# A change to a kernel

A Trainium2 kernel in raw Bass. Each change is traced through the code before it is run; then its result is given, and at the end why.

## The inputs

From the reference program:

~~~python
D_MODEL = 1024
BATCH = 1
SEQ = 256
DEPTH = 2
HEAD_DIM = 64
N_HEADS = D_MODEL // HEAD_DIM
N_HEADS_MOBA = N_HEADS // 2
N_HEADS_DIL = N_HEADS - N_HEADS_MOBA
D_MOBA = N_HEADS_MOBA * HEAD_DIM
D_DIL = N_HEADS_DIL * HEAD_DIM
D_FF = 4 * D_MODEL
MOBA_BLOCK = 256
MOBA_TOPK = 3
MOBA_Q_BLOCK = 32
DILATED_CONFIGS = ((128, 1), (512, 4), (2048, 16))
DIL_Q_BLOCK = 64
ROPE_THETA = 10000.0
NORM_EPS = 1e-6
NEG_INF = -1e30
kernel_name = "hymba_moba_dilated_hybrid"
_drawn_inputs = setup_inputs
def setup_inputs(seed: int = 0) -> dict:
    key = jax.random.key(seed)
    ks = jax.random.split(key, 10)
    f32 = jnp.float32
    return {
        "x": jax.random.normal(ks[0], (BATCH, SEQ, D_MODEL), f32),
        "attn_norm": 1.0 + 0.02 * jax.random.normal(ks[1], (DEPTH, D_MODEL), f32),
        "w_in": jax.random.normal(ks[2], (DEPTH, D_MODEL, 3 * D_MODEL), f32) * D_MODEL ** -0.5,
        "moba_out_norm": 1.0 + 0.02 * jax.random.normal(ks[3], (DEPTH, D_MOBA), f32),
        "dil_out_norm": 1.0 + 0.02 * jax.random.normal(ks[4], (DEPTH, D_DIL), f32),
        "w_out": jax.random.normal(ks[5], (DEPTH, D_MODEL, D_MODEL), f32) * (2 * D_MODEL) ** -0.5,
        "mlp_norm": 1.0 + 0.02 * jax.random.normal(ks[6], (DEPTH, D_MODEL), f32),
        "w_up": jax.random.normal(ks[7], (DEPTH, D_MODEL, D_FF), f32) * D_MODEL ** -0.5,
        "w_down": jax.random.normal(ks[8], (DEPTH, D_FF, D_MODEL), f32) * D_FF ** -0.5,
        "final_norm": 1.0 + 0.02 * jax.random.normal(ks[9], (D_MODEL,), f32),
    }
def setup_inputs(seed=0):
    import zlib
    import numpy as np
    out = dict(_drawn_inputs(seed))
    spreads = {}
    factors = {}
    for name, (base, spread) in spreads.items():
        noise = np.random.default_rng([zlib.crc32(name.encode()), seed]).standard_normal(out[name].shape)
        drawn = base * np.exp(spread * noise) if base else spread * noise
        out[name] = __import__('jax').numpy.asarray(drawn.astype(out[name].dtype))
    for name, factor in factors.items():
        out[name] = (out[name] * factor).astype(out[name].dtype)
    return out
~~~

## The kernel

This version passes the check below. Parts that the changes do not touch are left out, as marked.

~~~python
import math
import numpy as np
import concourse.bass as bass
from concourse import mybir
from contextlib import ExitStack
F32 = mybir.dt.float32
F32R = mybir.dt.float32r
BF16 = mybir.dt.bfloat16
ALU = mybir.AluOpType
ACT = mybir.ActivationFunctionType
P = 128
D_MODEL = 1024
SEQ = 256
DEPTH = 2
HEAD_DIM = 64
HALF = HEAD_DIM // 2
N_HEADS = D_MODEL // HEAD_DIM
SET_HEADS = N_HEADS // 2
D_SET = SET_HEADS * HEAD_DIM
D_FF = 4 * D_MODEL
SCALE = HEAD_DIM ** -0.5
DILATED_CONFIGS = ((128, 1), (512, 4), (2048, 16))
ROPE_THETA = 10000.0
NORM_EPS = 1e-6
NEG_INF = -1e30
TOK = SEQ // P
KT = D_MODEL // P
BANK = 512
CHUNK = 2048
UNIT = CHUNK // 2
RING = 4
UNITS_HELD = 2 * RING
GROUPS = 3 * D_MODEL // BANK
IN_CHUNKS = 2 * GROUPS
OUT_CHUNKS = D_MODEL * D_MODEL // (P * CHUNK)
ATT_UNITS = 2 * (IN_CHUNKS + OUT_CHUNKS)
UPS = D_FF // BANK * 2
CHUNKS = IN_CHUNKS + OUT_CHUNKS + 2 * UPS
UNITS = 2 * CHUNKS
FIRST_UP = IN_CHUNKS + OUT_CHUNKS
WARM_UP = 8
HI_AHEAD = 6
LO_AHEAD = 4
VISITS = CHUNKS // RING
MLP_TURNS = (UPS - 2) // 2
SPLIT_TURNS = MLP_TURNS - 1
GROUP_COLUMNS = [3, 4, 5, 0, 1, 2]
ROPE_GROUPS = {0: 0, 1: 1, 3: 2, 4: 3}
V_GROUPS = {2: 0, 5: 1}
QK_STEPS = [19, 21, 23, 25, 29, 31, 33, 35, 43, 44, 45, 46, 48, 49, 50, 51]
QK_AT = {s: h for h, s in enumerate(QK_STEPS)}
NORM_AT = {s + 1: h for s, h in QK_AT.items()}
PT_AT = {s + 3 + h // 12: h for s, h in QK_AT.items()}
PV_AT = {29: (0, 1), 42: (2, 3), 50: (4, 5), 56: (6, 7)}
QUADS_AT = {19: 0, 29: 4, 42: 8, 48: 12}
SQUARES_LATE = {30: (0, 1), 43: (2, 3), 51: (4, 5), 57: (6, 7)}
LAST_PAIR = {p: pairs[-1] for pairs in PV_AT.values() for p in pairs}
CROSS_AT = [{36: ((4, 0),), 40: ((4, 1),)},
            {8: ((0, 0), (0, 1)), 13: ((1, 0),), 16: ((1, 1),), 36: ((4, 0),), 40: ((4, 1),)}]
SUM_AT = [{36: (4, 0), 40: (4, 1)},
          {8: (0, 0), 9: (0, 1), 14: (1, 0), 16: (1, 1), 36: (4, 0), 40: (4, 1)}]
APART = {(l, *half): n for n, (l, half) in enumerate((l, half) for l in range(DEPTH) for half in SUM_AT[l].values())}
ROPE_ROW = 9
ROPE_AT = {10: (0, 0), 12: (0, 1), 14: (1, 0), 18: (1, 1), 28: (3, 0), 32: (3, 1), 37: (4, 0), 41: (4, 1)}
V_AT = {8 * g + 4 * t + 4: (g, t) for g in V_GROUPS for t in range(TOK)}
TAIL = 56
STAT_D = 47
X_AT = {TAIL + n: n for n in range(2 * TOK)}
PAIRS = N_HEADS // 2
SET_PAIRS = PAIRS // 2
SET_ADDS = SET_PAIRS - 1
HI_LATE = {28: 3, 30: 2}
HI_AT = {s + HI_LATE.get(s, int(s % 8 in (0, 4))): s // 2 + HI_AHEAD for s in range(0, 2 * ATT_UNITS, 2)}
TR_X, TR_M, TRS = 0, KT, 2 * KT
ST_X, ST_D, ST_A, ST_M, STATS = 0, 1, 2, 3, 4
def hybrid_kernel(nc, x_d, w_in, w_out, w_up, w_down, final_g, gain_rows_d, ident_d, masks_d, rope_d,
                  out_d):
    ctx = ExitStack()
    with ctx:
        def sb(name, shape, dt=F32):
            return ctx.enter_context(nc.sbuf_tensor(name, [P, *shape], dt))
        def sem(name):
            return ctx.enter_context(nc.semaphore(name))
        raw = sb("raw", [RING, CHUNK])
        w_hi = sb("w_hi", [RING, CHUNK], F32R)
        w_lo = sb("w_lo", [RING, CHUNK], F32R)
        x = sb("x", [TOK, D_MODEL])
        xt = sb("xt", [KT, 2, SEQ], F32R)
        ot_hi = sb("ot_hi", [KT, SEQ], F32R)
        ot_lo = sb("ot_lo", [KT, SEQ], F32R)
        squares = sb("squares", [TOK, D_MODEL], BF16)
# ... lines 92 to 104 left out
        h_hi = ot_hi[:, 0:4, :].rearrange("p (b j) t -> p b j t", b=2)
        h_lo = ot_lo[:, 0:4, :].rearrange("p (b j) t -> p b j t", b=2)
# ... lines 107 to 113 left out
        gain_rows = ctx.enter_context(nc.sbuf_tensor("gain_rows", [n_gains, P], F32))
# ... lines 115 to 119 left out
        sums = sb("sums", [STATS, TOK])
        means = sb("means", [STATS, TOK])
        rstd = sb("rstd", [STATS, TOK])
        powers = sb("powers", [2, TOK])
        ones = sb("ones", [1])
        psum = ctx.enter_context(nc.psum_tensor("psum", [P, 8, BANK], F32))
        banks = [psum[:, n, :] for n in range(8)]
        t_bank, o_bank, row_bank = banks[6], banks[7], banks[7]
        acc_d = [[banks[0], banks[3]], [banks[1], banks[2]]]
# ... lines 129 to 152 left out
        weights_used = sem("weights_used")
        half_done = sem("half_done")
        x_updated = sem("x_updated")
        x_mid = sem("x_mid")
# ... lines 157 to 160 left out
        summed = sem("summed")
        mean_done = sem("mean_done")
# ... lines 163 to 171 left out
        scored = sem("scored")
        masked = sem("masked")
        exp_done = sem("exp_done")
        inv_done = sem("inv_done")
        normed = sem("normed")
        p_turned = sem("p_turned")
        p_copied = sem("p_copied")
        pv_done = sem("pv_done")
        o_hi_done = sem("o_hi_done")
        o_split = sem("o_split")
        o_squared = sem("o_squared")
        o_sums_added = sem("o_sums_added")
        o_summed = sem("o_summed")
        acc_a_done = sem("acc_a_done")
        acc_mlp_done = sem("acc_mlp_done")
        cross_copied = sem("cross_copied")
        up_summed = sem("up_summed")
        h_done = sem("h_done")
        h_hi_done = sem("h_hi_done")
        h_split = sem("h_split")
        x_gained = sem("x_gained")
        final_by_dve = sem("final_by_dve")
        final_by_act = sem("final_by_act")
        out_written = sem("out_written")
        block = ctx.enter_context(nc.Block())
        x_v = x_d[0].rearrange("(t p) n -> p t n", p=P)
        in_v = w_in.rearrange("l (k p) n -> l p k n", p=P)
        out_v = w_out.rearrange("l (k p) n -> l p k n", p=P)
        up_v = w_up.rearrange("l (k p) n -> l p k n", p=P)
        down_v = w_down.rearrange("l (k p) n -> l p k n", p=P)
        def used(l, u):
            return l * UNITS + u + (1 + UNITS_HELD)
        def group_bank(g, t):
            return banks[3 * t]
        def qk_banks(g, hg):
            first = 2 * hg + 4 * int(g == 1)
            return psum[:, first:first + 2, :]
        def qk_half(l, g, hg):
            return l * 8 + 2 * ROPE_GROUPS[g] + hg
        def as_loaded(part):
            return part.rearrange("p (n i c) -> p n i c", i=2, c=HALF)
        def halves_apart(unit):
            return unit.rearrange("p (i n c) -> p n i c", i=2, c=HALF)
        def tile_apart(w, k):
            part = slice(k // 2 % 2 * UNIT, (k // 2 % 2 + 1) * UNIT)
            return halves_apart(w[:, k // 4, part])[:, k % 2 * SET_HEADS:(k % 2 + 1) * SET_HEADS, :, :]
        def turns_heads(c):
            return isinstance(c, int) and c < IN_CHUNKS and c // 2 in ROPE_GROUPS
        def score_bank(h):
            return banks[(1, 2, 4, 5)[h % 4]]
        def half_group(l, g):
            return l * (GROUPS - 1) + g
        def turned_tile(x_or_m, k):
            return x_or_m[k % 4][:, k // 4 * SEQ:(k // 4 + 1) * SEQ]
        def o_tile(p):
            return o_bank[:, p % 2 * SEQ:(p % 2 + 1) * SEQ]
        def o_gain(p):
            column = p + (2 * KT + SET_PAIRS if p < SET_PAIRS else 2 * KT - SET_PAIRS)
            return gains[:, column:column + 1]
        def visit(l, c):
            return l * (16 * VISITS) + 16 * (c // RING + 1)
        def wait_all(eng, constant, *others):
            values = [eng.compute_val(value) for _, value in others]
            eng.wait_ge(*constant)
            for (other, _), value in zip(others, values):
                eng.wait_ge(other, value)
        @block.sync
        def _(sp):
            sp.dma_start(x[:, :, 0:SEQ], x_v[:, :, 0:SEQ]).then_inc(x_loaded[0], 16)
            sp.dma_start(x[:, :, SEQ:BANK], x_v[:, :, SEQ:BANK]).then_inc(x_loaded[1], 16)
            def load(l, c, slot, src, k, after_first=False):
                pool_too = [(first_lo_half, l)] if after_first and l > 0 else []
                wait_all(sp, (split_done, UNITS_HELD), (split_done, l * UNITS + c * 2 + 2), *pool_too)
                sp.dma_start(raw[:, slot, :].rearrange("p (k n) -> p k n", k=k), src)\
                    .then_inc(raw_ready[slot], 16)
            def at(view, l):
                return view[bass.ds(l, 1)].rearrange("a p k n -> p (a k) n")
            for l in range(DEPTH):
                cols = slice(GROUP_COLUMNS[0] * BANK, (GROUP_COLUMNS[0] + 1) * BANK)
                if l == 0:
                    for k in range(2, 4):
                        part = slice(k * BANK, (k + 1) * BANK)
                        sp.dma_start(raw[:, 0, part].rearrange("p (k n) -> p k n", k=1),
                                     at(in_v[:, :, k:k + 1, cols], l)).then_inc((tile_loaded[2], raw_ready[0])[k - 2], 16)
                    sp.dma_start(x[:, :, BANK:D_MODEL], x_v[:, :, BANK:D_MODEL]).then_inc(x_loaded[2], 16)
                    for half in range(2):
                        k = 4 + 2 * half
# ... lines 259 to 261 left out
                else:
                    wait_all(sp, (split_done, UNITS_HELD), (split_done, l * UNITS + 2))
                    sp.dma_start(raw[:, 0, 0:BANK].rearrange("p (k n) -> p k n", k=1),
                                 at(in_v[:, :, 0:1, cols], l)).then_inc(first_ready[0], 16)
                    sp.dma_start(raw[:, 0, BANK:UNIT].rearrange("p (k n) -> p k n", k=1),
                                 at(in_v[:, :, 1:2, cols], l)).then_inc(first_ready[1], 16)
                    sp.dma_start(raw[:, 0, UNIT:CHUNK].rearrange("p (k n) -> p k n", k=2),
                                 at(in_v[:, :, 2:4, cols], l)).then_inc(raw_ready[0], 16)
                for c in range(2 if l == 0 else 1, IN_CHUNKS):
                    cols = GROUP_COLUMNS[c // 2] * BANK
# ... lines 272 to 280 left out
                def load_up(l, c, i, slot):
                    src = up_v[bass.ds(l, 1), :, :, bass.ds(i * SEQ, SEQ)]
                    load(l, c, slot, src.rearrange("a p k n -> p (a k) n"), KT)
                def load_down(l, c, i, slot):
                    src = down_v[bass.ds(l, 1), :, bass.ds(i * 2, 2), :]
                    load(l, c, slot, src.rearrange("a p k n -> p (a k) n"), 2)
# ... lines 287 to 298 left out
            def store(t, n):
                cols = slice(n * BANK, (n + 1) * BANK)
                sp.dma_start(out_d[0][t * P:(t + 1) * P, cols], x[:, t, cols]).then_inc(out_written, 16)
            sp.wait_ge(final_by_act, 1)
            store(0, 1)
# ... lines 304 to 309 left out
        def _(pool):
# ... lines 311 to 314 left out
            pool.affine_select(ident[:, :], ones[:, :].broadcast_to([P, P]), [[-1, P]], ALU.is_equal, 0.0,
                               base=0, channel_multiplier=1).then_inc(ident_made, 1)
            def inverse_rms(l, n, width=D_MODEL):
                if n in (ST_X, ST_M):
                    wait_all(pool, (powers_set, 3), (summed, l * 2 + int(n == ST_M) + 2))
                    pool.tensor_scalar(means[:, n, :], sums[:, n, :], 1.0 / width, NORM_EPS,
                                       ALU.mult, ALU.add).then_inc(mean_done, 1)
                pool.wait_ge(mean_done, l * STATS + n + 1)
                pool.tensor_tensor(rstd[:, n, :], means[:, n, :], powers[:, int(n == ST_M), :],
                                   ALU.pow).then_inc(rstd_done, 1)
            def rope_sum(l, g, hg):
                j = ROPE_GROUPS[g]
                pool.wait_ge(rope_terms, qk_half(l, g, hg) + 1)
                if l > 0 or j > 1:
                    pool.wait_ge(scored, l * N_HEADS + (4 * hg + 4 if j > 1 else 4 * hg + 4 - SET_HEADS))
                dst = (q_t, k_t)[j % 2][:, hg, :, :]
                a, b = (r[:, hg, :].rearrange("p (i t) -> p i t", i=2) for r in (rope_a, rope_b))
                pool.tensor_tensor(dst[:, 0, :], a[:, 0, :], b[:, 1, :], ALU.subtract)
                pool.tensor_tensor(dst[:, 1, :], a[:, 1, :], b[:, 0, :], ALU.add).then_inc(rope_done, 1)
            def add_squares(l, p):
                st, n = divmod(p, SET_PAIRS)
                pool.wait_ge(o_squared, l * PAIRS + p + 1)
                before = (l * 2 + st) * SET_ADDS + n - 1
                if before > 0:
                    pool.wait_ge(o_sums_added, before)
                if n == 1 and before > 0:
                    pool.wait_ge(o_summed, l * 2 + st)
                pool.tensor_tensor(o_sum[:, :], o_sq[:, 0, :] if n == 1 else o_sum[:, :], o_sq[:, n % 2, :],
                                   ALU.add).then_inc(o_sums_added, 1)
            for l in range(DEPTH):
                if l > 0:
# ... lines 346 to 369 left out
        def _(act):
# ... lines 371 to 380 left out
            def hi(l, c, slot, half, seen=None):
                if seen is not None:
                    act.wait_ge(raw_ready[slot], seen)
                act.wait_ge(weights_used, l * UNITS + c * 2 + (half + 1))
                part = slice(half * UNIT, (half + 1) * UNIT)
                dst, src = w_hi[:, slot, part], raw[:, slot, part]
                if turns_heads(c):
                    dst, src = halves_apart(dst), as_loaded(src)
                act.copy(dst, src).then_inc(hi_done, 1)
            def turned_to_hi(l, n, tile, dst, gain):
                act.wait_ge(turned, l * TRS + n + 1)
                if n == TR_X:
                    act.wait_ge(gains_done, l + 1)
                act.activation(dst, tile, ACT.Copy, scale=gains[:, gain:gain + 1]).then_inc(turned_hi, 1)
            def o_square(l, p):
                added = (l * 2 + p // SET_PAIRS) * SET_ADDS + (p % SET_PAIRS // 2)
                if added > 0:
                    act.wait_ge(o_sums_added, added)
                act.activation(o_sq[:, p % 2, :], o_tile(p), ACT.Square).then_inc(o_squared, 1)
            def o_to_hi(l, p):
                act.activation(ot_hi[:, p, :], o_tile(p), ACT.Copy, scale=o_gain(p)).then_inc(o_hi_done, 1)
            def square_sums(l, n):
                act.wait_ge(summed, l * 2 + int(n == ST_M) + 1)
                for t in range(TOK):
                    last = act.activation(squares[:, t, :], x[:, t, :], ACT.Square,
                                          accum_out=sums[:, n, t:t + 1])
                last.then_inc(summed, 1)
            for l in range(DEPTH):
                def x_to_hi(l, k):
                    turned_to_hi(l, TR_X + k, turned_tile(x_banks, k), xt[:, k, 0, :], k)
                def tile_to_hi(k, loaded):
                    act.wait_ge(*loaded)
                    part = slice(k % 4 * BANK, (k % 4 + 1) * BANK)
                    act.copy(tile_apart(w_hi, k), as_loaded(raw[:, k // 4, part]))\
                        .then_inc(hi_done if k % 2 else tile_hi, 1)
                if l == 0:
                    act.wait_ge(weights_used, UNITS_HELD)
                    for k in range(4):
                        tile_to_hi(k, (*[(sem_, 16) for sem_ in tile_loaded], (raw_ready[0], 16))[k])
# ... lines 420 to 426 left out
                else:
                    act.wait_ge(weights_used, l * UNITS + 1)
                    act.wait_ge(first_ready[0], l * 16)
                    act.copy(tile_apart(w_hi, 0), as_loaded(raw[:, 0, 0:BANK])).then_inc(first_hi, 1)
                    act.wait_ge(first_ready[1], l * 16)
                    act.copy(tile_apart(w_hi, 1), as_loaded(raw[:, 0, BANK:UNIT])).then_inc(hi_done, 1)
                    for k in range(4):
                        x_to_hi(l, k)
# ... lines 435 to 440 left out
                for s in range(2 * ATT_UNITS):
                    if s in V_AT:
# ... lines 443 to 445 left out
                        else:
                            act.wait_ge(weights_used, used(l, 4 * g + 3))
                        act.wait_ge(rstd_done, l * STATS + ST_X + 1)
                        act.activation(v[:, V_GROUPS[g], t, :], group_bank(g, t)[:, :], ACT.Copy,
                                       scale=rstd[:, ST_X, t:t + 1]).then_inc(v_done, 1)
                    for g, hg in CROSS_AT[l].get(s, ()):
                        if g > 0 and hg == 0:
                            act.wait_ge(half_done, half_group(l, g))
                        else:
                            act.wait_ge(weights_used, used(l, 4 * g + 3))
                        act.wait_ge(rope_terms, qk_half(l, g, hg) - 1)
                        act.copy(qk_raw[:, hg, :, :], qk_banks(g, hg)[:, :, SEQ:2 * SEQ]).then_inc(cross_kept, 1)
# ... lines 458 to 488 left out
                def h_to_hi(l, i, b, c_up):
                    act.wait_ge(weights_used, used(l, c_up * 2 + 1))
                    act.copy(up_cross[:, :, :], up_banks[b][:, :, SEQ:2 * SEQ]).then_inc(cross_copied, 1)
                    act.wait_ge(h_done, l * UPS + i + 1)
                    act.wait_ge(weights_used, used(l, i * 4 + (2 * (FIRST_UP - 2) + 1)))
                    act.copy(h_hi[:, b, :, :], up_sq[:, :, :]).then_inc(h_hi_done, 1)
                def hi_chunk(l, c, slot, seen):
                    for half in range(2):
                        hi(l, c, slot, half, seen if half == 0 else None)
                hi_chunk(l, FIRST_UP + 2, (FIRST_UP + 2) % RING, visit(l, FIRST_UP + 2))
                h_to_hi(l, 0, 0, FIRST_UP)
                for c in (FIRST_UP + 3, FIRST_UP + 4):
                    hi_chunk(l, c, c % RING, visit(l, c))
                with act.Fori(0, SPLIT_TURNS) as j:
                    for b in range(2):
                        h_to_hi(l, j * 2 + (1 + b), (1 + b) % 2, j * 4 + (FIRST_UP + 1 + 2 * b))
                        for c in (FIRST_UP + 5 + 2 * b, FIRST_UP + 6 + 2 * b):
                            hi_chunk(l, j * 4 + c, c % RING, visit(l, c) + j * 16)
                h_to_hi(l, UPS - 3, 1, CHUNKS - 7)
                for c in (CHUNKS - 3, CHUNKS - 2):
                    hi_chunk(l, c, c % RING, visit(l, c))
                h_to_hi(l, UPS - 2, 0, CHUNKS - 5)
                hi_chunk(l, CHUNKS - 1, (CHUNKS - 1) % RING, visit(l, CHUNKS - 1))
                h_to_hi(l, UPS - 1, 1, CHUNKS - 3)
            for t in range(TOK):
                for n in range(2):
                    act.wait_ge(x_updated, 2 * TOK * DEPTH + 2 * t + n + 1)
                    act.wait_ge(summed, DEPTH * 2 + 2 * t + n + 1)
                    act.activation(squares[:, t, n * BANK:(n + 1) * BANK],
                                   x[:, t, n * BANK:(n + 1) * BANK], ACT.Square,
                                   scale=D_MODEL ** -0.5, accum_out=sums[:, n, t:t + 1]).then_inc(summed, 1)
            for t in range(TOK):
                act.wait_ge(rstd_done, DEPTH * STATS + t + 1)
                act.wait_ge(x_gained, t + 1)
                act.activation(x[:, t, BANK:D_MODEL], rope_a[:, t, :], ACT.Copy,
                               scale=rstd[:, ST_X, t:t + 1]).then_inc(final_by_act, 1)
            act.wait_ge(final_by_act, 2)
            act.dma_start(out_d[0][P:SEQ, BANK:D_MODEL], x[:, 1, BANK:D_MODEL]).then_inc(out_written, 16)
        @block.vector
        def _(dve):
            dve.sem_inc(split_done, UNITS_HELD)
            dve.sem_inc(x_updated, 2 * TOK)
            def lo(l, c, slot, half):
                dve.wait_ge(hi_done, l * UNITS + c * 2 + (half + 1))
                part = slice(half * UNIT, (half + 1) * UNIT)
                lo_t, src, hi_t = w_lo[:, slot, part], raw[:, slot, part], w_hi[:, slot, part].bitcast(F32)
                if turns_heads(c):
                    lo_t, src, hi_t = halves_apart(lo_t), as_loaded(src), halves_apart(hi_t)
                dve.tensor_tensor(lo_t, src, hi_t, ALU.subtract).then_inc(split_done, 1)
            def turned_to_lo(l, n, tile, hi_t, lo_t, gain, left):
                dve.wait_ge(turned_hi, l * TRS + left + 1)
                dve.scalar_tensor_tensor(out=lo_t, in0=tile, scalar=gains[:, gain:gain + 1],
                                         in1=hi_t.bitcast(F32), op0=ALU.mult, op1=ALU.subtract)\
                    .then_inc(turned_lo, 1)
            def x_to_lo(l, tr, tiles, k, gain0):
                turned_to_lo(l, tr + k, turned_tile(tiles, k), xt[:, k, 0, :], xt[:, k, 1, :], gain0 + k, tr + k)
            def o_to_lo(l, p):
                dve.wait_ge(o_hi_done, l * PAIRS + LAST_PAIR[p] + 1)
                dve.scalar_tensor_tensor(out=ot_lo[:, p, :], in0=o_tile(p), scalar=o_gain(p),
                                         in1=ot_hi[:, p, :].bitcast(F32), op0=ALU.mult, op1=ALU.subtract)\
                    .then_inc(o_split, 1)
            def o_mean(l, n, stat):
                dve.wait_ge(o_summed, l * 2 + int(n == ST_A) + 1)
                dve.tensor_scalar(means[:, n, :], stat, 1.0 / D_SET, NORM_EPS, ALU.mult, ALU.add)\
                    .then_inc(mean_done, 1)
            def norm(l, h):
                dve.wait_ge(exp_done, l * N_HEADS + h + 3)
                dve.reciprocal(row_inv[:, :, h:h + 1], row_sum[:, :, h:h + 1]).then_inc(inv_done, 1)
                dve.wait_ge(inv_done, l * N_HEADS + h + 1)
                for t in range(TOK):
                    part = probs[:, h % 4, 0:P] if t == 0 else probs[:, h % 4, P:3 * P]
                    last = dve.tensor_scalar(part, part, row_inv[:, t, h:h + 1], None, ALU.mult)
                last.then_inc(normed, 1)
            def add_to_x(bank, t, n, stat, done):
                part = x[:, t, n * BANK:(n + 1) * BANK]
                dve.scalar_tensor_tensor(out=part, in0=bank[:, :], scalar=rstd[:, stat, t:t + 1], in1=part,
                                         op0=ALU.mult, op1=ALU.add).then_inc(done, 1)
            def scale_rope(l):
                wait_all(dve, (rope_loaded, 16), (row_turned, l + 1))
                if l > 0:
                    dve.wait_ge(rope_terms, l * 8)
                dve.tensor_tensor(rope_r[:, :, :], rope_tab[:, :, :],
                                  row_bank[:, 0:SEQ].unsqueeze(1).broadcast_to([P, 2, SEQ]), ALU.mult)\
                    .then_inc(rope_scaled, 1)
            def add_cross(l, g, hg):
                dve.wait_ge(cross_kept, APART[l, g, hg] + 1)
                dve.tensor_tensor(qk_raw[:, hg, :, :], qk_banks(g, hg)[:, :, 0:SEQ], qk_raw[:, hg, :, :], ALU.add)\
                    .then_inc(acc_summed, 1)
            def rope_products(l, g, hg):
# ... lines 578 to 584 left out
                else:
                    early = hg == 0 and g > 0
                    dve.wait_ge(*((half_done, half_group(l, g)) if early else (weights_used, used(l, 4 * g + 3))))
                    if g == 3:
                        raw_qk = group_bank(g, hg)[:, :].rearrange("p (i t) -> p i t", i=2)
# ... lines 590 to 593 left out
                dve.tensor_tensor(a, raw_qk, cos, ALU.mult)
                dve.tensor_tensor(b, raw_qk, sin, ALU.mult).then_inc(rope_terms, 1)
            def first_lo(l):
                dve.wait_ge(first_hi, l)
                dve.tensor_tensor(tile_apart(w_lo, 0), as_loaded(raw[:, 0, 0:BANK]),
                                  tile_apart(w_hi, 0).bitcast(F32), ALU.subtract).then_inc(split_done, 1)
            dve.memset(squares[:, 1, 0:BANK], 1.0).then_inc(ones_set, 1)
            dve.wait_ge(gains_turned, 1)
            dve.tensor_copy(gains[:, :], banks[7][:, 0:layer_gains]).then_inc(gains_done, 1)
            def keep_gains():
                dve.tensor_copy(gains_all[:, 0:n_gains], banks[7][:, 0:n_gains])
                dve.tensor_copy(gains_all[:, n_gains:n_gains + layer_gains], banks[7][:, 0:layer_gains])\
                    .then_inc(gains_kept, 1)
            for l in range(DEPTH):
                def tile_to_lo(k):
                    dve.wait_ge(*((hi_done, k // 2 + 1) if k % 2 else (tile_hi, k // 2 + 1)))
                    part = slice(k % 4 * BANK, (k % 4 + 1) * BANK)
                    dve.tensor_tensor(tile_apart(w_lo, k), as_loaded(raw[:, k // 4, part]),
                                      tile_apart(w_hi, k).bitcast(F32), ALU.subtract)\
                        .then_inc(split_done if k % 2 else tile_split, 1)
                def x_lo(k):
                    x_to_lo(l, TR_X, x_banks, k, 0)
# ... lines 616 to 634 left out
                for s in range(2 * ATT_UNITS):
# ... lines 636 to 663 left out
                    if s in X_AT:
                        n, t = divmod(X_AT[s], TOK)
                        if X_AT[s] == 0:
                            dve.wait_ge(weights_used, used(l, 2 * IN_CHUNKS + 3))
                            dve.wait_ge(rstd_done, l * STATS + ST_D + 1)
                        add_to_x(acc_d[t][n], t, n, ST_D, x_d_added)
                o_mean(l, ST_A, stat)
                dve.wait_ge(rstd_done, l * STATS + ST_A + 1)
                dve.wait_ge(x_d_added, l * 4 + 4)
                for n in range(2):
                    for t in range(TOK):
                        if (n, t) == (1, 1):
                            for k in range(3):
                                x_to_lo(l, TR_M, m_banks, k, KT)
                            dve.wait_ge(weights_used, used(l, ATT_UNITS - 1))
                        else:
                            dve.wait_ge(acc_a_done, l * 3 + 2 * n + t + 1)
# ... lines 681 to 689 left out
                def square_relu(l, i, b):
                    dve.wait_ge(cross_copied, l * UPS + i + 1)
                    dve.tensor_tensor(up_cross[:, :, :], up_banks[b][:, :, 0:SEQ], up_cross[:, :, :], ALU.add)\
                        .then_inc(up_summed, 1)
                    dve.wait_ge(up_summed, l * UPS + i + 1)
                    dve.scalar_tensor_tensor(out=up_sq[:, :, :], in0=up_cross[:, :, :], scalar=0.0,
                                             in1=up_cross[:, :, :], op0=ALU.max, op1=ALU.mult).then_inc(h_done, 1)
                def h_to_lo(l, i, b):
                    dve.wait_ge(h_hi_done, l * UPS + i + 1)
                    dve.tensor_tensor(h_lo[:, b, :, :], up_sq[:, :, :],
                                      h_hi[:, b, :, :].bitcast(F32), ALU.subtract).then_inc(h_split, 1)
                def lo_chunk(l, c, slot):
                    for half in range(2):
                        lo(l, c, slot, half)
                def slice_and_split(l, i, b, c, slot):
                    square_relu(l, i, b)
                    lo(l, c, slot, 0)
                    h_to_lo(l, i, b)
                    lo(l, c, slot, 1)
# ... lines 709 to 714 left out
                        c = FIRST_UP + 5 + 2 * b
                        slice_and_split(l, j * 2 + (1 + b), (1 + b) % 2, j * 4 + c, c % RING)
                        lo_chunk(l, j * 4 + (c + 1), (c + 1) % RING)
                slice_and_split(l, UPS - 3, 1, CHUNKS - 3, (CHUNKS - 3) % RING)
                lo_chunk(l, CHUNKS - 2, (CHUNKS - 2) % RING)
                slice_and_split(l, UPS - 2, 0, CHUNKS - 1, (CHUNKS - 1) % RING)
                square_relu(l, UPS - 1, 1)
                h_to_lo(l, UPS - 1, 1)
                if l + 1 < DEPTH:
                    first_lo(l + 1)
                dve.wait_ge(rstd_done, l * STATS + ST_M + 1)
                if l + 1 < DEPTH:
                    for n in range(2):
                        for t in range(TOK):
                            if (n, t) == (1, 1):
                                for k in range(4):
                                    x_to_lo(l + 1, TR_X, x_banks, k, 0)
                                dve.wait_ge(weights_used, used(l, UNITS - 1))
                            else:
                                dve.wait_ge(acc_mlp_done, l * 3 + 2 * n + t + 1)
                            add_to_x(acc_d[t][n], t, n, ST_M, x_updated)
            def last_update(t, n):
                l = DEPTH - 1
                if (t, n) == (1, 1):
                    dve.wait_ge(weights_used, used(l, UNITS - 1))
                else:
                    dve.wait_ge(acc_mlp_done, l * 3 + 2 * t + n + 1)
                add_to_x(acc_d[t][n], t, n, ST_M, x_updated)
            def final_mean(t):
                dve.wait_ge(summed, DEPTH * 2 + 2 * t + 3)
                dve.scalar_tensor_tensor(out=means[:, ST_X, t:t + 1], in0=sums[:, 0, t:t + 1], scalar=NORM_EPS,
                                         in1=sums[:, 1, t:t + 1], op0=ALU.add, op1=ALU.add)\
                    .then_inc(mean_done, 1)
            def gain_only(t):
                dve.wait_ge(x_updated, 2 * TOK * DEPTH + 2 * t + 2)
                dve.tensor_tensor(rope_a[:, t, :], x[:, t, BANK:D_MODEL], final_gain[:, BANK:D_MODEL], ALU.mult)\
                    .then_inc(x_gained, 1)
            def gain_and_norm(t):
                dve.wait_ge(rstd_done, DEPTH * STATS + t + 1)
                dve.scalar_tensor_tensor(out=x[:, t, 0:BANK], in0=x[:, t, 0:BANK], scalar=rstd[:, ST_X, t:t + 1],
                                         in1=final_gain[:, 0:BANK], op0=ALU.mult, op1=ALU.mult)\
                    .then_inc(final_by_dve, 1)
            last_update(0, 0)
            last_update(0, 1)
            dve.wait_ge(final_gain_loaded, 16)
            gain_only(0)
            last_update(1, 0)
            final_mean(0)
            last_update(1, 1)
            gain_only(1)
            final_mean(1)
            gain_and_norm(0)
            gain_and_norm(1)
        @block.tensor
        def _(pe):
            pe.sem_inc(weights_used, UNITS_HELD)
            pe.sem_inc(p_turned, 4)
            pe.sem_inc(pv_done, 4)
            pe.wait_ge(ones_set, 1)
            def warm_up(n):
                for _ in range(n):
                    pe.matmul(banks[6][:, :], squares[:, 1, 0:P], squares[:, 1, 0:BANK], start=True, stop=True)
            warm_up(8)
            pe.wait_ge(ident_made, 1)
            def unit_ready(l, c, half):
                pe.wait_ge(split_done, l * UNITS + c * 2 + (half + 1 + UNITS_HELD))
            def three(out, s_hi, s_lo, m_hi, m_lo, first, last):
                pe.matmul(out, s_hi, m_hi, start=first, stop=False)
                pe.matmul(out, s_hi, m_lo, start=False, stop=False)
                return pe.matmul(out, s_lo, m_hi, start=False, stop=last)
            def turn(out, src, k):
                for t in range(TOK):
                    last = pe.transpose(out[:, t * P:(t + 1) * P], src[:, t, k * P:(k + 1) * P], ident[:, :])
                return last
            def turn_x(tiles, ks):
                for k in ks:
                    turn(turned_tile(tiles, k), x, k).then_inc(turned, 1)
            def feature_tile(w, k, slot, hg, i):
                first = k % 4 // 2 * UNIT + i * BANK + (k % 2 * 2 + hg) * P
                return w[:, slot, first:first + P]
            def with_both(g, k, slot, hg, i, first):
                return pe.matmul(qk_banks(g, hg)[:, i, :], feature_tile(w_hi, k, slot, hg, i),
                                 xt[:, k, :, :].rearrange("p a b -> p (a b)"), start=first, stop=False)
            def with_lo(g, k, slot, hg, i):
                return pe.matmul(qk_banks(g, hg)[:, i, SEQ:2 * SEQ], feature_tile(w_lo, k, slot, hg, i), xt[:, k, 0, :],
                                 start=False, stop=k == KT - 1)
            def both_tiles(g, k, slot, hg):
                for i in range(2):
                    with_both(g, k, slot, hg, i, k == 0)
                for i in range(2):
                    last = with_lo(g, k, slot, hg, i)
                return last
            def half_in_one_bank(hg, i, k, slot):
                out = group_bank(3, hg)[:, i * SEQ:(i + 1) * SEQ]
                return three(out, feature_tile(w_hi, k, slot, hg, i), feature_tile(w_lo, k, slot, hg, i),
                             xt[:, k, 0, :], xt[:, k, 1, :], k == 0, k == KT - 1)
            def together(g, k, slot, hg, i):
                return three(qk_banks(g, hg)[:, i, 0:SEQ], feature_tile(w_hi, k, slot, hg, i),
                             feature_tile(w_lo, k, slot, hg, i), xt[:, k, 0, :], xt[:, k, 1, :], k == 0, k == KT - 1)
            def first_project_in(k):
# ... lines 815 to 832 left out
                if k % 2 == 1:
                    last.then_inc(weights_used, 1)
            def project_in(l, s):
                g = s // 8
# ... lines 837 to 856 left out
                if g == 3:
                    for n in range(4):
                        k = j % 2 * 4 + n
                        last = half_in_one_bank(half, j // 2, k, (2 * g + j % 2) % RING)
                        if half == 1 and j >= 2 and n % 2 == 1:
                            last.then_inc(weights_used, 1)
                    if half == 0 and j == 3:
                        last.then_inc(half_done, 1)
# ... lines 865 to 877 left out
                if half == 1:
                    last.then_inc(weights_used, 1)
                elif j == 3:
                    last.then_inc(half_done, 1)
            def first_group(l, u, k):
# ... lines 883 to 898 left out
                else:
                    both_tiles(0, k, slot, 0)
                    with_both(0, k, slot, 1, 1, True)
                    with_lo(0, k, slot, 1, 1)
                    pe.wait_ge(x_updated, l * 4 + 4)
                    with_both(0, k, slot, 1, 0, True)
                    with_lo(0, k, slot, 1, 0)
                if k % 2 == 1:
                    last.then_inc(weights_used, 1)
            def project_out(l, acc, k, u, t, n, first, last):
                c = u // 2
                cols = slice((u % 2) * UNIT + n * BANK, (u % 2) * UNIT + (n + 1) * BANK)
                tok = slice(t * P, (t + 1) * P)
                return three(acc[t][n][:, :], ot_hi[:, k, tok], ot_lo[:, k, tok],
                             w_hi[:, c % RING, cols], w_lo[:, c % RING, cols], first, last)
            def score_quad(l, h):
# ... lines 915 to 921 left out
                for t in range(TOK):
                    cols = slice(0, P) if t == 0 else slice(P, 3 * P)
                    for i in range(2):
                        for j in range(4):
                            mm = pe.matmul(score_bank(h + j)[:, cols], q_t[rows[j], hg, i, t * P:(t + 1) * P],
                                           k_t[rows[j], hg, i, 0:(t + 1) * P], start=i == 0, stop=i == 1)
                            if (t, i) == (1, 1):
                                mm.then_inc(scored, 1)
            def attention(l, s):
                if s == ROPE_ROW:
                    pe.wait_ge(rstd_done, l * STATS + ST_X + 1)
                    for t in range(TOK):
                        last = pe.transpose(row_bank[:, t * P:(t + 1) * P],
# ... lines 935 to 946 left out
                if s in PV_AT:
# ... lines 948 to 953 left out
                    if pairs[0] == SET_PAIRS:
                        pe.wait_ge(mean_done, l * STATS + ST_D + 1)
                    rows = [slice(e * HEAD_DIM, (e + 1) * HEAD_DIM) for e in range(2)]
                    for p in pairs:
# ... lines 958 to 971 left out
            def sum_squares(l, st, stat):
                pe.wait_ge(powers_set, 3)
                pe.wait_ge(o_sums_added, (l * 2 + st + 1) * SET_ADDS)
                for t in range(TOK):
                    last = pe.matmul(stat[:, t:t + 1], o_sum[:, t * P:(t + 1) * P], ones[:, :],
                                     start=True, stop=True)
                last.then_inc(o_summed, 1)
            def up_row(l, c, slot, b, k):
                if k % 4 == 0:
                    unit_ready(l, c, k // 4)
                cols = [slice(k * SEQ + f * P, k * SEQ + (f + 1) * P) for f in range(2)]
                for f in range(2):
                    pe.matmul(up_banks[b][:, f, :], w_hi[:, slot, cols[f]],
                              xt[:, k, :, :].rearrange("p a b -> p (a b)"), start=k == 0, stop=False)
                for f in range(2):
                    last = pe.matmul(up_banks[b][:, f, SEQ:2 * SEQ], w_lo[:, slot, cols[f]], xt[:, k, 0, :],
                                     start=False, stop=k == KT - 1)
                if k % 4 == 3:
                    last.then_inc(weights_used, 1)
            def up(l, c, slot, b):
                for k in range(KT):
                    up_row(l, c, slot, b, k)
            def down(l, i, c, slot, b, first=False, last=False):
                pe.wait_ge(h_split, l * UPS + i + 1)
                if last:
                    unit_ready(l, c, 1)
                    for step in range(2 * TOK):
                        n, t = divmod(step, TOK) if l + 1 < DEPTH else (step % 2, step // 2)
                        if step == 2 * TOK - 1 and l + 1 < DEPTH:
                            pe.wait_ge(x_updated, l * 4 + 6)
                            turn_x(x_banks, range(4))
                        for j in range(2):
                            cols = slice(j * UNIT + n * BANK, j * UNIT + (n + 1) * BANK)
                            tok = slice(t * P, (t + 1) * P)
                            mm = three(acc_d[t][n][:, :], h_hi[:, b, j, tok], h_lo[:, b, j, tok],
                                       w_hi[:, slot, cols], w_lo[:, slot, cols], False, j == 1)
                        if step < 2 * TOK - 1:
                            mm.then_inc(acc_mlp_done, 1)
                    mm.then_inc(weights_used, 2)
                    return
                for j in range(2):
                    unit_ready(l, c, j)
                    for t in range(TOK):
                        for n in range(2):
                            cols = slice(j * UNIT + n * BANK, j * UNIT + (n + 1) * BANK)
                            tok = slice(t * P, (t + 1) * P)
                            mm = three(acc_d[t][n][:, :], h_hi[:, b, j, tok], h_lo[:, b, j, tok],
                                       w_hi[:, slot, cols], w_lo[:, slot, cols], first and j == 0, False)
                    mm.then_inc(weights_used, 1)
            for l in range(DEPTH):
                for s in range(4 * IN_CHUNKS):
# ... lines 1023 to 1035 left out
                    if s == (3 if l == 0 else 2):
                        pe.wait_ge(x_loaded[2], 16)
                        pe.wait_ge(x_updated, l * 4 + 4)
                        pe.wait_ge(turned_lo, l * TRS + TR_X + 4)
                        turn_x(x_banks, range(4, KT))
                    project_in(l, s)
                    attention(l, s)
                for t in range(TOK):
                    for n in range(2):
# ... lines 1045 to 1048 left out
                        for k in range(4):
# ... lines 1050 to 1054 left out
                            if (t, n) == (1, 1):
                                mm.then_inc(weights_used, 1)
                            if k % 2 == 1:
                                attention(l, 4 * IN_CHUNKS + 4 * t + 2 * n + k // 2)
                u0 = 2 * IN_CHUNKS + 4
                pe.wait_ge(masked, l * N_HEADS + N_HEADS)
                def first_tokens(k):
                    unit_ready(l, (u0 + k) // 2, k % 2)
                    pe.wait_ge(o_split, l * PAIRS + SET_PAIRS + k + 1)
                    for n in range(2):
                        project_out(l, acc_a, 4 + k, u0 + k, 0, n, k == 0, False)
# ... lines 1066 to 1074 left out
                pe.wait_ge(o_split, l * PAIRS + PAIRS)
                project_out(l, acc_a, 7, u0 + 3, 0, 0, False, True).then_inc(acc_a_done, 1)
                sum_squares(l, 1, stat)
                for t, n in ((1, 0), (0, 1)):
                    project_out(l, acc_a, 7, u0 + 3, t, n, False, True).then_inc(acc_a_done, 1)
                pe.wait_ge(mean_done, l * STATS + ST_A + 1)
                for k in range(4):
                    if k == 2:
                        pe.wait_ge(x_mid, l * 4 + 2)
                        turn_x(m_banks, range(4))
                    project_out(l, acc_a, 4 + k, u0 + k, 1, 1, k == 0, k == 3).then_inc(weights_used, 1)
                for k in range(KT):
                    if k == 2:
                        pe.wait_ge(x_mid, l * 4 + 4)
                        pe.wait_ge(turned_lo, l * TRS + TR_M + 4)
                        turn_x(m_banks, range(4, KT))
# ... lines 1091 to 1101 left out
def shape_constants():
    ident = np.eye(P, dtype=np.float32)
    inv = (1.0 / ROPE_THETA ** (np.arange(0, HEAD_DIM, 2, dtype=np.float64) / HEAD_DIM)).astype(np.float32)
    ang = (np.arange(SEQ, dtype=np.float32)[:, None] * inv[None, :]).astype(np.float64)
    rope = np.stack([np.cos(ang).T, np.sin(ang).T], axis=1).astype(np.float32)
    rope = np.ascontiguousarray(np.tile(rope, (P // HALF, 1, 1)))
    d = np.arange(P)[:, None] - np.arange(2 * P)[None, :] + P
    counts = sum(((d <= w) & (d % r == 0)).astype(np.int64) for w, r in DILATED_CONFIGS)
    dilated = np.where((d >= 0) & (counts > 0), np.log(np.maximum(counts, 1)) / SCALE, NEG_INF)
    causal = np.where(d >= 0, 0.0, NEG_INF)
    masks = np.ascontiguousarray(np.stack([dilated, causal], axis=1).astype(np.float32))
    return ident, masks, rope
_INS = ["x", "w_in", "w_out", "w_up", "w_down", "final_norm"]
def kernel(**inputs):
# ... lines 1116 to 1125 left out
    args = [nc.dram_tensor(n, a.shape, _mybir.dt.from_np(a.dtype), kind="ExternalInput").ap()
            for n, a in arrays.items()]
    args.append(nc.dram_tensor("out", (1, SEQ, D_MODEL), _mybir.dt.float32, kind="ExternalOutput").ap())
# ... lines 1129 to 1132 left out
~~~

## The check

Each version is built for the chip and then run in the instruction-level simulator with its race detector on. The run must end, and the outputs must be finite and agree with the reference within bounds. A version can fail by a data race, a semaphore race, a deadlock, NaN or inf, wrong values, a read of memory that it has not written, or a refusal by the build. The simulator fills memory that was never written with NaN and refuses most reads of bytes that still belong to an earlier tile. The race detector takes semaphore waits and drains, with what follows from them, as order. Queue order serves between TensorE's matmuls and transposes, except in the row-tile case below; on another engine it does not order a compute instruction's write after an earlier compute instruction's read, whatever the distance. It also counts as data races, when nothing orders them, two engines on one PSUM bank and 32-partition quadrant, reads included; two matmuls from different row tiles of one tiling mode into one bank and quadrant; and two Pool instructions in which different Q7 cores both read or both write the same 16 partitions, the cores being counted from each operand's start partition. A wait on an engine's compute instruction covers its earlier compute instructions. Most reads of SBUF or PSUM bytes last written under another tensor's name are refused, padding included.

## Change 1, to the kernel above

~~~diff
--- before.py
+++ after.py
@@ -66,6 +66,7 @@
 TAIL = 56
 STAT_D = 47
 X_AT = {TAIL + n: n for n in range(2 * TOK)}
+LAST_PARTS = [slice(0, SEQ), slice(SEQ, BANK)]
 PAIRS = N_HEADS // 2
 SET_PAIRS = PAIRS // 2
 SET_ADDS = SET_PAIRS - 1
@@ -190,6 +191,7 @@
         h_hi_done = sem("h_hi_done")
         h_split = sem("h_split")
         x_gained = sem("x_gained")
+        three_quarters = sem("three_quarters")
         final_by_dve = sem("final_by_dve")
         final_by_act = sem("final_by_act")
         out_written = sem("out_written")
@@ -219,6 +221,8 @@
             return isinstance(c, int) and c < IN_CHUNKS and c // 2 in ROPE_GROUPS
         def score_bank(h):
             return banks[(1, 2, 4, 5)[h % 4]]
+        def last_bank(part):
+            return banks[4 + part.start // SEQ][:, 0:SEQ]
         def half_group(l, g):
             return l * (GROUPS - 1) + g
         def turned_tile(x_or_m, k):
@@ -510,12 +514,12 @@
                 h_to_hi(l, UPS - 2, 0, CHUNKS - 5)
                 hi_chunk(l, CHUNKS - 1, (CHUNKS - 1) % RING, visit(l, CHUNKS - 1))
                 h_to_hi(l, UPS - 1, 1, CHUNKS - 3)
+            last_columns = [slice(BANK + part.start, BANK + part.stop) for part in LAST_PARTS]
             for t in range(TOK):
-                for n in range(2):
+                for n, cols in enumerate([slice(0, BANK)] + (last_columns if t == 1 else [slice(BANK, D_MODEL)])):
                     act.wait_ge(x_updated, 2 * TOK * DEPTH + 2 * t + n + 1)
                     act.wait_ge(summed, DEPTH * 2 + 2 * t + n + 1)
-                    act.activation(squares[:, t, n * BANK:(n + 1) * BANK],
-                                   x[:, t, n * BANK:(n + 1) * BANK], ACT.Square,
+                    act.activation(squares[:, t, cols], x[:, t, cols], ACT.Square,
                                    scale=D_MODEL ** -0.5, accum_out=sums[:, n, t:t + 1]).then_inc(summed, 1)
             for t in range(TOK):
                 act.wait_ge(rstd_done, DEPTH * STATS + t + 1)
@@ -733,20 +737,29 @@
                             else:
                                 dve.wait_ge(acc_mlp_done, l * 3 + 2 * n + t + 1)
                             add_to_x(acc_d[t][n], t, n, ST_M, x_updated)
-            def last_update(t, n):
-                l = DEPTH - 1
-                if (t, n) == (1, 1):
-                    dve.wait_ge(weights_used, used(l, UNITS - 1))
+            def last_update(t, n, order, done):
+                dve.wait_ge(acc_mlp_done, (DEPTH - 1) * 3 + order)
+                add_to_x(acc_d[t][n], t, n, ST_M, done)
+            def last_columns(part):
+                dve.wait_ge(x_mid, DEPTH * 2 * TOK + 1)
+                if part.stop < BANK:
+                    dve.wait_ge(acc_mlp_done, (DEPTH - 1) * 3 + 5)
                 else:
-                    dve.wait_ge(acc_mlp_done, l * 3 + 2 * t + n + 1)
-                add_to_x(acc_d[t][n], t, n, ST_M, x_updated)
-            def final_mean(t):
+                    dve.wait_ge(weights_used, used(DEPTH - 1, UNITS - 1))
+                cols = x[:, 1, BANK + part.start:BANK + part.stop]
+                dve.scalar_tensor_tensor(out=cols, in0=last_bank(part), scalar=rstd[:, ST_M, 1:2], in1=cols,
+                                         op0=ALU.mult, op1=ALU.add).then_inc(x_updated, 1)
+            def two_sums(t, out):
                 dve.wait_ge(summed, DEPTH * 2 + 2 * t + 3)
-                dve.scalar_tensor_tensor(out=means[:, ST_X, t:t + 1], in0=sums[:, 0, t:t + 1], scalar=NORM_EPS,
-                                         in1=sums[:, 1, t:t + 1], op0=ALU.add, op1=ALU.add)\
+                return dve.scalar_tensor_tensor(out=out, in0=sums[:, 0, t:t + 1], scalar=NORM_EPS,
+                                                in1=sums[:, 1, t:t + 1], op0=ALU.add, op1=ALU.add)
+            def last_mean():
+                dve.wait_ge(summed, DEPTH * 2 + 2 * TOK + 2)
+                dve.wait_ge(three_quarters, 1)
+                dve.tensor_tensor(means[:, ST_X, 1:2], means[:, ST_D, 1:2], sums[:, 2, 1:2], ALU.add)\
                     .then_inc(mean_done, 1)
             def gain_only(t):
-                dve.wait_ge(x_updated, 2 * TOK * DEPTH + 2 * t + 2)
+                dve.wait_ge(x_updated, 2 * TOK * DEPTH + 3 * t + 2)
                 dve.tensor_tensor(rope_a[:, t, :], x[:, t, BANK:D_MODEL], final_gain[:, BANK:D_MODEL], ALU.mult)\
                     .then_inc(x_gained, 1)
             def gain_and_norm(t):
@@ -754,15 +767,18 @@
                 dve.scalar_tensor_tensor(out=x[:, t, 0:BANK], in0=x[:, t, 0:BANK], scalar=rstd[:, ST_X, t:t + 1],
                                          in1=final_gain[:, 0:BANK], op0=ALU.mult, op1=ALU.mult)\
                     .then_inc(final_by_dve, 1)
-            last_update(0, 0)
-            last_update(0, 1)
+            last_update(0, 0, 1, x_updated)
+            last_update(0, 1, 2, x_updated)
+            last_update(1, 1, 3, x_mid)
             dve.wait_ge(final_gain_loaded, 16)
             gain_only(0)
-            last_update(1, 0)
-            final_mean(0)
-            last_update(1, 1)
+            last_update(1, 0, 4, x_updated)
+            two_sums(0, means[:, ST_X, 0:1]).then_inc(mean_done, 1)
+            for part in LAST_PARTS:
+                last_columns(part)
+            two_sums(1, means[:, ST_D, 1:2]).then_inc(three_quarters, 1)
             gain_only(1)
-            final_mean(1)
+            last_mean()
             gain_and_norm(0)
             gain_and_norm(1)
         @block.tensor
@@ -991,13 +1007,45 @@
             def up(l, c, slot, b):
                 for k in range(KT):
                     up_row(l, c, slot, b, k)
+            def last_down(l, b, slot):
+                def parts_of(t, n, j):
+                    first_column, tok = j * UNIT + n * BANK, slice(t * P, (t + 1) * P)
+                    return h_hi[:, b, j, tok], h_lo[:, b, j, tok], first_column
+                def whole(t, n):
+                    for j in range(2):
+                        s_hi, s_lo, first_column = parts_of(t, n, j)
+                        cols = slice(first_column, first_column + BANK)
+                        mm = three(acc_d[t][n][:, :], s_hi, s_lo, w_hi[:, slot, cols], w_lo[:, slot, cols],
+                                   False, j == 1)
+                    mm.then_inc(acc_mlp_done, 1)
+                whole(0, 0)
+                whole(0, 1)
+                s_hi, s_lo, first_column = parts_of(1, 1, 0)
+                pe.matmul(acc_d[1][1][:, :], s_hi, w_hi[:, slot, first_column:first_column + BANK],
+                          start=False, stop=True).then_inc(acc_mlp_done, 1)
+                whole(1, 0)
+                for part in LAST_PARTS:
+                    out = last_bank(part)
+                    s_hi, s_lo, first_column = parts_of(1, 1, 0)
+                    cols = slice(first_column + part.start, first_column + part.stop)
+                    pe.matmul(out, s_hi, w_lo[:, slot, cols], start=True, stop=False)
+                    pe.matmul(out, s_lo, w_hi[:, slot, cols], start=False, stop=False)
+                    s_hi, s_lo, first_column = parts_of(1, 1, 1)
+                    cols = slice(first_column + part.start, first_column + part.stop)
+                    mm = three(out, s_hi, s_lo, w_hi[:, slot, cols], w_lo[:, slot, cols], False, True)
+                    if part.stop < BANK:
+                        mm.then_inc(acc_mlp_done, 1)
+                mm.then_inc(weights_used, 2)
             def down(l, i, c, slot, b, first=False, last=False):
                 pe.wait_ge(h_split, l * UPS + i + 1)
                 if last:
                     unit_ready(l, c, 1)
+                    if l + 1 == DEPTH:
+                        last_down(l, b, slot)
+                        return
                     for step in range(2 * TOK):
-                        n, t = divmod(step, TOK) if l + 1 < DEPTH else (step % 2, step // 2)
-                        if step == 2 * TOK - 1 and l + 1 < DEPTH:
+                        n, t = divmod(step, TOK)
+                        if step == 2 * TOK - 1:
                             pe.wait_ge(x_updated, l * 4 + 6)
                             turn_x(x_banks, range(4))
                         for j in range(2):
~~~

### Trace

1. Hunks in diff order:
   - `LAST_PARTS` = columns 0:256 and 256:512.
   - New semaphore `three_quarters`.
   - `last_bank(part)`: columns 0:256 of banks 4 and 5.
   - ACT final squares: token tile 1 gets three pieces. They touch `squares`, `x`, `sums[:, 2, 1:2]`, `summed` and `x_updated`.
   - DVE: `last_update` takes an order and a semaphore. `last_columns`, `two_sums` and `last_mean` are new, and `gain_only` has a new count. They touch `x_mid`, `means[:, ST_D, 1:2]` and `mean_done`.
   - DVE call order changes.
   - PE: `last_down` for the last layer touches banks 0 to 5, `acc_mlp_done` and `weights_used`. The old step loop remains for layer 0.

2. Arithmetic of tile (1,1). The full sum needs six products: hi·hi, hi·lo and lo·hi for j = 0 and for j = 1. Bank 2 (`acc_d[1][1]`) receives only j=0 hi·hi, `start=False, stop=True`, on columns `first_column` = 512 to 1024. Each part then does j=0 `s_hi`·`w_lo` with `start=True`, j=0 `s_lo`·`w_hi`, and `three` for j=1 with `False, True`. Part 0 reads columns 512:768 (j=0) and 1536:1792 (j=1); part 1 reads 768:1024 and 1792:2048. All six products appear once. DVE adds bank 2 times `rstd[:, ST_M, 1:2]`, then banks 4 and 5 times the same scalar. The sum is complete.

3. Does `start=True` in bank 4 or 5 destroy an open group? The Trainium skill's PSUM page says the flag clears the written bits of the whole 2 KiB bank in the written quadrants. The running down accumulators are banks 0 to 3, so they are untouched. Each new part has its own bank, so part 1's start does not clear part 0.

4. Who used banks 4 and 5 before? The definition of `up_banks` is left out. With 0 to 3 accumulating, up sums can only occupy 4 to 7. PE enters after `pe.wait_ge(h_split, l * UPS + i + 1)` with i=15, value 32. That increment comes from `h_to_lo(15)`, which follows `h_hi_done`, then `h_done`, then `up_summed`, then `cross_copied`. Both the ACT copy and the DVE addition for slice 15 have finished, and slice 14's readers precede them in waited chains. Whichever b holds banks 4 and 5, its reads are closed. Earlier readers of banks 4 and 5 lie still further back.

5. PE counts, layer 1, base 3 for `acc_mlp_done`: (0,0) gives 4, (0,1) 5, partial (1,1) 6, (1,0) 7, part 0 gives 8. DVE waits 3+1, 3+2, 3+3, 3+4 in that order, then 3+5 = 8 for part 0. Part 1 has stop = 512, not below `BANK`, and waits for `used(1, UNITS - 1)`, reached only with `mm.then_inc(weights_used, 2)` on the last matmul. The skill states that matmuls complete in program order, so each increment covers its group.

6. Can PE and DVE meet on one bank? While DVE reads bank 2 (value 6), PE moves to bank 1 and then to 4. Bank 2 is not written again. DVE reads bank 1 at value 7 while PE is on 4 or 5, and bank 4 at value 8 while PE writes 5. Bank 5 is read after PE ends. No shared bank and quadrant.

7. Weight data: `unit_ready(l, c, 1)` waits for the later half. DVE produces both halves in order, and `w_hi` was read by DVE for that subtraction. Both j halves are ready before the first matmul.

8. `x_updated`: 4 seeded plus 4 from layer 0 is 8. Then (0,0) makes 9, (0,1) 10, (1,0) 11, part 0 12, part 1 13. ACT waits 9 and 10 for t=0; for t=1, 8+2+n+1 gives 11, 12, 13, matching columns 0:512, 512:768, 768:1024. `gain_only(0)` waits 10, and `gain_only(1)` waits 8+3+2 = 13. Exact.

9. Is the intermediate `x[:, 1, 512:1024]` ordered on DVE? Its increment goes to `x_mid`. PE's waits `l * 4 + 2` and `l * 4 + 4` imply four increments per layer, hence 8 before this one. `last_columns` waits `DEPTH * 2 * TOK + 1` = 9, which this write alone supplies. Both parts are issued behind it, and they touch disjoint columns. ACT at 12 reads 512:768 while DVE writes 768:1024: disjoint.

10. `summed`: waits of `l * 2 + 1` imply a start of 1, so 5 after two layers. Final pieces wait 5, 6, 7, 8, 9 and leave 10. `two_sums(0)` waits 7, both tile-0 pieces. `two_sums(1)` waits 9, which covers n=0 and n=1 of tile 1. `last_mean` waits 4+4+2 = 10, which covers n=2. `sums` has four rows, so row 2 exists; it is written by ACT's `accum_out` before this first read in the tail. Each square carries scale 1/32 inside, giving 1/1024 on the sum, and `NORM_EPS` enters once through `two_sums(1)`.

11. `means[:, ST_D, 1:2]`: Pool's last reader is the layer 1 `inverse_rms(ST_D)`, and DVE had waited for `rstd_done` at `ST_D + 1` before the X_AT adds. DVE's same-engine read in `last_mean` is guarded by `dve.wait_ge(three_quarters, 1)`. `mean_done` still gets exactly two tail increments, in the order tile 0, tile 1, so Pool's unchanged tail (lines left out) sees the same counts. Bytes of `ST_X` column 0 and column 1 differ, so the second write misses Pool's first read.

12. Late overwrites of `x`. ACT writes `x[:, 1, BANK:]` after `rstd_done` for tile 1, which follows `last_mean` and hence `summed` 10, so its own square reads are done. It also waits for `x_gained` 2, so DVE's read is done. `gain_and_norm` has the same chain for columns 0:512.

13. Deadlock? PE's `last_down` waits for nothing past its entry. DVE needs `summed` 7 after issuing (1,0), and ACT needs only `x_updated` 10. `two_sums(1)` needs `summed` 9, hence `x_updated` 12, issued already. `last_mean` needs 13, issued too. No cycle.

14. Legality: every DVE instruction has at most one PSUM tensor; `last_bank` is 256 fp32 columns; the `rstd` scalars are [P,1] from SBUF. The ACT list `last_columns` and the DVE function of that name live in separate functions. One semaphore and no SBUF are added. The layer 0 loop keeps its earlier (n, t) order and its transpose wait.

15. The riskiest new access is the second and third update of `x[:, 1, 512:1024]` after the partial one, together with the reuse of banks 4 and 5. The first is closed by `dve.wait_ge(x_mid, DEPTH * 2 * TOK + 1)`, the second by the `h_split` wait. No traced place yields a fault, so the forecast is a pass, with small doubt left for the unseen bank aliases and Pool's tail.

Verdict before the run: it passes the check (chance of passing: 93 in 100).

### Result

The version passed the check.

## Why change 1 passed

A near version failed with a data race:

~~~text
RaceCondition: Single-core race (core 0)
READ(x) without proper synchronization with prior op WRITE(x) which is DVE instruction #638, but this READ is only synchronized with DVE instructions through #637.
Prior Instruction I-2437 : DVE TensorScalarPtr wait:S[acc_mlp_done]>=6 out=[dt.float32@x_set+1536:[[2048, 128], [1, 512]]] in=[dt.float32@psum_set+1024:[[4096, 128], [1, 512]], dt.float32@rstd_set+7:[[8, 128], [1, 1]], dt.float32@x_set+1536:[[2048, 128], [1, 512]]] op0=AluOpType.mult reverse0=False op1=AluOpType.add reverse1=False apply_transpose=False is_tensor_scalar_addr=False is_scalar_tensor_tensor=True is_tensor_tensor_scan=False negate_second_output=False  update:S[x_mid]++1
[cut]
~~~

From that version to this one:

~~~diff
--- before.py
+++ after.py
@@ -742,4 +742,5 @@
                 add_to_x(acc_d[t][n], t, n, ST_M, done)
             def last_columns(part):
+                dve.wait_ge(x_mid, DEPTH * 2 * TOK + 1)
                 if part.stop < BANK:
                     dve.wait_ge(acc_mlp_done, (DEPTH - 1) * 3 + 5)
~~~

The easiest break was the double update of `x[:, 1, BANK:D_MODEL]`. `last_update(1, 1, 3, x_mid)` writes all 512 columns from bank 2; `last_columns` then reads and rewrites them in two parts, on the same engine.

The line that orders this is `dve.wait_ge(x_mid, DEPTH * 2 * TOK + 1)`, value 9. Layers 0 and 1 raise `x_mid` to 8, so only the partial update makes 9.

The near version lacks just that wait. Its message names the partial update, DVE #638: it waits for `acc_mlp_done` 6, reads `psum_set+1024` and raises `x_mid`. The reader is cut off; it is likely the first `last_columns` part. "Through #637" fits. Before that part, `gain_only(0)` waits for `x_updated` 10 and `two_sums(0, ...)` for `summed` 7, which ACT reaches after `x_updated` 10. The value 10 comes from `last_update(0, 1, 2, x_updated)`, likely #637. The `acc_mlp_done` waits order PE work, not #638.

The deciding rule comes from the message: an earlier write on DVE's own queue does not count as ordered without a wait or an explicit drain. The Trainium skill's VectorE page agrees that the DRAIN does not make a same-engine read-after-write safe. That page also measured that one intervening DVE op removes the stale read, and here `gain_only(0)`, `last_update(1, 0, 4, x_updated)` and `two_sums(0, ...)` stand between the pair, so the fault shown is the race detector's; harm on a chip for this pair is not shown.

The trace in hindsight. Step 9 decided it: it named the partial write to `x`, counted `x_mid` to 9 and quoted the wait that the near version lacks. Recounted: `acc_mlp_done` 4 to 8, `x_updated` 9 to 13, `summed` 6 to 10, and `used(1, 95)` = 200 = 8 + 192.

Step 4 rested on the unprinted `up_banks`, step 9 on `x_mid` increments inferred from PE's waits, step 10 on an unprinted seed of `summed`, and step 11 on Pool's unprinted tail. The pass settles these doubts for the simulator only.

To carry over. When one VectorE update of a tile is split into successive read-modify-writes, check that each later one that touches the same columns as an earlier one comes behind a wait on a semaphore value that shows that earlier write complete, or that an explicit drain stands between; waits on PE's progress do not order the two where PE has not itself waited for the earlier write.
